# A change to a kernel

A Trainium2 kernel in raw Bass. Each change is traced through the code before it is run; then its result is given, and at the end why.

## The inputs

From the reference program:

~~~python
D_MODEL = 1024
BATCH = 1
SEQ = 512
DEPTH = 2
GRID_W = 64
CTX_LEN = 256
HEAD_DIM = 64
FOURIER_GROUPS = 4
FOURIER_GROUP_DIM = 64
FOURIER_WIDTH = FOURIER_GROUPS * FOURIER_GROUP_DIM
RET_HEADS = 4
RET_DK = 64
RET_DV = 64
RET_QK_WIDTH = RET_HEADS * RET_DK
RET_WIDTH = RET_HEADS * RET_DV
RET_CHUNK = 128
ATT_HEADS = 8
ATT_KV_HEADS = 2
ATT_GROUP = ATT_HEADS // ATT_KV_HEADS
ATT_WIDTH = ATT_HEADS * HEAD_DIM
ATT_KV_WIDTH = ATT_KV_HEADS * HEAD_DIM
WINDOW = 128
ATT_BLOCK = 128
KEY_SPAN = ATT_BLOCK + 2 * WINDOW
D_MIX = FOURIER_WIDTH + RET_WIDTH + ATT_WIDTH
D_FF = 2816
N_MOD = 9
ROPE_BASE = 10000.0
ROPE_AXIS_PAIRS = HEAD_DIM // 4
NORM_EPS = 1e-6
NEG_INF = -1e30
IN_SIZES = (FOURIER_WIDTH, RET_QK_WIDTH, RET_QK_WIDTH, RET_WIDTH, RET_WIDTH, ATT_WIDTH, ATT_KV_WIDTH, ATT_KV_WIDTH)
IN_OFFSETS = tuple(int(o) for o in np.cumsum(IN_SIZES)[:-1])
D_IN = int(sum(IN_SIZES))
kernel_name = 'hybrid_fourier_retention_swa_macaron_dit'
def setup_inputs(seed: int = 0) -> dict:
    key = jax.random.key(seed)
    ks = jax.random.split(key, 16)
    nrm = jax.random.normal
    f32 = jnp.float32
    x = nrm(ks[0], (BATCH, SEQ, D_MODEL), f32)
    c = nrm(ks[1], (BATCH, D_MODEL), f32)
    ctx = nrm(ks[2], (BATCH, CTX_LEN, D_MODEL), f32)
    c_ctx = nrm(ks[3], (D_MODEL,), f32)
    norm_w = 1.0 + 0.05 * nrm(ks[4], (DEPTH, 3, D_MODEL), f32)
    w_ada = nrm(ks[5], (DEPTH, D_MODEL, N_MOD * D_MODEL), f32) * (0.5 * D_MODEL ** -0.5)
    b_ada = 0.02 * nrm(ks[6], (DEPTH, N_MOD * D_MODEL), f32)
    ffn_w_in = nrm(ks[7], (DEPTH, 2, D_MODEL, 2 * D_FF), f32) * (D_MODEL ** -0.5)
    ffn_w_out = nrm(ks[8], (DEPTH, 2, D_FF, D_MODEL), f32) * (D_FF ** -0.5)
    w_in = nrm(ks[9], (DEPTH, D_MODEL, D_IN), f32) * (D_MODEL ** -0.5)
    w_o = nrm(ks[10], (DEPTH, D_MIX, D_MODEL), f32) * (D_MIX ** -0.5)
    base_logit = jnp.asarray(np.log(2.0 ** (5.0 + np.arange(RET_HEADS)) - 1.0).astype(np.float32))
    ret_decay = base_logit[None, None, :] + 0.1 * nrm(ks[11], (DEPTH, 2, RET_HEADS), f32)
    ret_gn_w = 1.0 + 0.05 * nrm(ks[12], (DEPTH, RET_WIDTH), f32)
    attn_sink = 0.5 * nrm(ks[13], (DEPTH, ATT_HEADS), f32)
    final_norm_w = 1.0 + 0.05 * nrm(ks[14], (D_MODEL,), f32)
    return {'x': x, 'c': c, 'ctx': ctx, 'c_ctx': c_ctx, 'norm_w': norm_w, 'w_ada': w_ada, 'b_ada': b_ada,
            'ffn_w_in': ffn_w_in, 'ffn_w_out': ffn_w_out, 'w_in': w_in, 'w_o': w_o, 'ret_decay': ret_decay,
            'ret_gn_w': ret_gn_w, 'attn_sink': attn_sink, 'final_norm_w': final_norm_w}
def setup_inputs(seed=0):
    import zlib
    import numpy as np
    out = dict(_drawn_inputs(seed))
    spreads = {}
    factors = {'ret_gn_w': 8.0, 'attn_sink': 44.893}
    for name, (base, spread) in spreads.items():
        noise = np.random.default_rng([zlib.crc32(name.encode()), seed]).standard_normal(out[name].shape)
        drawn = base * np.exp(spread * noise) if base else spread * noise
        out[name] = jnp.asarray(drawn.astype(out[name].dtype))
    for name, factor in factors.items():
        out[name] = (out[name] * factor).astype(out[name].dtype)
    return out
~~~

## The kernel

This version passes the check below. Parts that the changes do not touch are left out, as marked.

~~~python
import numpy as np
import concourse.bass as bass
from concourse import mybir
from contextlib import ExitStack
P = 128
D = 1024
KD = D // P
SEQ = 512
CTX = 256
TOK = SEQ + CTX
DEPTH = 2
DFF = 2816
HALF = DFF // P // 2
NMOD = 9
MT = NMOD * KD
HD = 64
RH = 4
# ... lines 18 to 24 stand in the diff
AQ_COL = 1280
KV_HEADS = 2
GROUP = AH // KV_HEADS
# ... lines 28 to 30 left out
ADA_PIECES = 4
ADA_TILES = 2 * KD
def constants():
# ... lines 34 to 40 left out
    ident = np.eye(P)
    block = np.kron(np.eye(2), np.full((HD, HD), 1.0 / HD))
    q, k = np.arange(P)[:, None], np.arange(P)[None]
# ... lines 44 to 52 stand in the diff
    t = np.arange(SEQ)
    pos = np.where((d // 32)[:, None] == 0, t[None] // HD, t[None] % HD).astype(np.float32)
    angle = (pos * inv[d % pairs][:, None]).astype(np.float32).astype(np.float64)
# ... lines 56 to 59 left out
def transformer(nc, x, c, ctx_in, c_ctx, norm_w, w_ada, b_ada, ffn_w_in, ffn_w_out, w_in, w_o,
# ... lines 61 to 67 left out
    with ctx:
        def sem(name):
            return ctx.enter_context(nc.semaphore(name))
# ... lines 71 to 76 left out
        at = nc.sbuf_base - total
# ... lines 78 to 80 left out
        a0, x0, m0 = start["ahi"], start["xhi"], start["m"]
        def place(name, shape, dt, offset):
            return nc.alloc_sbuf_tensor_at(name, shape, dt, offset=offset)
        def sb(name, shape, dt=f32):
            return ctx.enter_context(nc.sbuf_tensor(name, shape, dt))
        h = place("h", [P, KD, TOK], f32, start["h"])
        xhi = place("xhi", [P, KD, TOK], f32r, start["xhi"])
        xlo = place("xlo", [P, KD, TOK], f32r, start["xlo"])
# ... lines 89 to 93 left out
        ada = [place(f"ada{q}", [P, ADA_TILES // ADA_PIECES, 2 * P], f32, at) for q, at in enumerate(
# ... lines 95 to 106 left out
        t0 = a0 + WIN_TILES * TOK * 4
        z = place("z", [P, WIN_TILES, TOK], f32, a0)
        dft_sb = place("dft_sb", [P, 2, SEQ // P, SEQ], f32, t0)
# ... lines 110 to 124 stand in the diff
        ak_lo = [place(f"ak_lo{v}", [P, TOK], f32r, (zt[7], m0 + 4 * TOK * 4)[v]) for v in range(KV_HEADS)]
        aq_st = [[place(f"aq_st{b}{v}", [P, TOK], f32r, ((start["ada"], start["ada"] + TOK * 4), (zt[4], zt[5]))[b][v])
                  for v in range(KV_HEADS)] for b in range(2)]
        vatt = place("vatt", [P, TOK // P, P], f32, zt[0])
        prob = place("prob", [P, 2, 640], f32, t0 + 3072)
        probT = place("probT", [P, 2, 640], f32, t0 + 3072 + 5120)
        otok = place("otok", [P, 2, P], f32, t0 + 3072 + 10240)
# ... lines 132 to 140 stand in the diff
        ident = consts[:, 0:P]
        block = consts[:, P:2 * P]
# ... lines 143 to 149 stand in the diff
        cond = sb("cond", [P, KD, 32])
        cond2 = sb("cond2", [P, ADA_TILES])
        mod = sb("mod", [P, DEPTH * MT, 2])
        acol = sb("acol", [P, KD, 2])
        gcol = sb("gcol", [P, KD, 2])
        sink = sb("sink", [P, DEPTH * AH])
# ... lines 156 to 162 stand in the diff
        den = sb("den", [P, 4])
        rden = sb("rden", [P, 4])
        fstat = sb("fstat", [P, SEQ // P])
        pg = [ctx.enter_context(nc.psum_tensor(f"pg{i}", [P, 1024], f32)) for i in range(2)]
        pn = ctx.enter_context(nc.psum_tensor("pn", [P, 1024], f32))
        p67 = ctx.enter_context(nc.psum_tensor("p67", [P, 1024], f32))
        pa = [p67[:, 0:512], p67[:, 512:1024]]
# ... lines 170 to 213 left out
        s_f2 = [sem(f"f2_done{l}") for l in range(DEPTH)]
        s_yhi = [sem(f"y_hi{l}") for l in range(DEPTH)]
# ... lines 216 to 232 stand in the diff
        s_ql = [sem(f"att_queries_lo{l}") for l in range(DEPTH)]
        s_as = [sem(f"att_scores{l}") for l in range(DEPTH)]
# ... lines 235 to 243 left out
        s_dv = sem("dve_chain")
# ... lines 245 to 304 left out
        def ada_runs(i, n):
# ... lines 306 to 310 left out
            runs, at = [], 0
            if skip:
                runs, at = [(0, 1, None, l)], 1
            while at < min(count + skip, n):
# ... lines 315 to 317 left out
                at = end
# ... lines 319 to 323 left out
        ret_blocks = TOK // P
        def att_units(l):
            blocks = range(TOK // P if l < DEPTH - 1 else SEQ // P)
# ... lines 327 to 336 stand in the diff
            lo, hi = max(n - 1, 0), min(n + 1, SEQ // P - 1)
            return lo, hi - lo + 1
# ... lines 339 to 342 left out
        def _(sp):
# ... lines 344 to 349 left out
            sp.dma_start(consts[:, :], small).then_inc(s_const, 16)
            sp.dma_start(window_sb[:, :], window).then_inc(s_const, 16)
            for tt in range(TOK // P):
                src = x[0] if tt < SEQ // P else ctx_in[0]
                r = tt * P - (0 if tt < SEQ // P else SEQ)
                sp.dma_start(xtok[:, tt, :], src[r:r + P, :]).then_inc(s_x[tt // 2], 16)
# ... lines 356 to 376 left out
            for i, (kind, l, m, hf, units, kt) in enumerate(phases):
# ... lines 378 to 439 left out
                else:
                    with sp.Fori(0, units // 2) as j:
                        for s in range(2):
                            cols = ds(j * (2 * P) + s * P, P)
                            src = [w_o[l][0:512, cols].rearrange("(k p) n -> p k n", p=P)] + [
# ... lines 445 to 456 left out
        def _(pool):
            nc.gpsimd.memset(cond[:, :, :], 0.0).then_inc(s_ones, 1)
            nc.gpsimd.memset(eps[:, :], EPS).then_inc(s_ones, 1)
            nc.gpsimd.memset(ones[:, :], 1.0).then_inc(s_ones, 1)
            def low(out, src, high):
# ... lines 462 to 475 stand in the diff
                    for half in range(2):
                        low(ak_lo[v][HD * half:HD * half + HD, :], z[own, AK_T, :], ak_hi[v][own, :]
                            ).then_inc(s_kl[l], 1)
                for t in range(GROUP):
                    for v in range(KV_HEADS):
                        own, oth = slice(HD * v, HD * v + HD), slice(HD - HD * v, 2 * HD - HD * v)
                        st = aq_st[t % 2][v]
                        pool.wait_ge(s_qh[l], KV_HEADS * t + v + 1)
                        low(st[oth, 0:tq], z[own, AQ_T + t, 0:tq], st[own, 0:tq]).then_inc(s_ql[l], 1)
        @blk.tensor
        def _(pe):
            def split_product(s, kt, i, hi, lo, t, before):
                parts = [(0, SEQ)] + ([(SEQ, TOK)] if t == TOK else [])
                last = None
# ... lines 490 to 496 left out
                last.then_inc(s_unit[s], 1)
# ... lines 498 to 598 left out
            def mix(i, l):
# ... lines 600 to 604 left out
                for tt in range(nt):
                    if tt >= 2:
                        pe.wait_ge(s_pq[l][tt % 2], tt // 2)
                    for ft in range(2):
                        last = nc.tensor.matmul(pa[tt % 2][:, ft * 256:ft * 256 + 256],
                                                z[:, F_T + ft, tt * P:(tt + 1) * P], cs64, start=True, stop=True)
                    last.then_inc(s_f1[l], 1)
                for b in range(2):
                    pe.wait_ge(s_pq[l][b], nt // 2)
                pe.wait_ge(s_dft[l], 16)
                for ft in range(2):
                    dst = (pn, pg[0])[ft]
                    for tt in range(nt):
                        for cs in range(2):
                            w = pq[:, tt, ft * 256 + cs * P:ft * 256 + cs * P + P]
                            if tt < SEQ // P:
                                last = nc.tensor.matmul(dst[:, 0:SEQ], w, dft_sb[:, cs, tt],
                                                        start=(tt == 0 and cs == 0), stop=(tt == 3 and cs == 1))
                            else:
# ... lines 624 to 675 stand in the diff
                    lo, nk = local_keys(n)
                    if q >= 2:
                        pe.wait_ge(s_p[l], q - 1)
                    if q % pair_units(l) == 0:
                        pe.wait_ge(s_ql[l], KV_HEADS * (t + 1))
                    w = aq_st[t % 2][s][:, n * P:(n + 1) * P]
                    if nk:
                        c0 = SEQ - nk * P
                        sides = ([(c0, 0)] if n > 0 else []) + ([(SEQ - P, 1)] if n < SEQ // P - 1 else [])
                        for part_, (k, first_) in enumerate(((ak_hi, True), (ak_lo, False))):
                            nc.tensor.matmul(pg[q % 2][:, c0:SEQ], w, k[s][:, lo * P:(lo + nk) * P], start=first_,
                                             stop=False, skip_group_check=True)
                        for c, side in sides:
                            nc.tensor.matmul(pg[q % 2][:, c:c + P], ident_r[:, :], window_r[:, side], start=False,
                                             stop=(c, side) == sides[-1], skip_group_check=True)
# ... lines 691 to 708 stand in the diff
                    pe.wait_ge(s_p[l], q + 1)
# ... lines 710 to 712 left out
                    for j in range(nk + 2):
                        dst = j * P if j < nb else 512 + (j - nb) * P
                        last = nc.tensor.transpose(pn[:, dst:dst + P], prob[:, q % 2, j * P:(j + 1) * P], ident)
                    last.then_inc(s_pt[l], 1)
                def att_values(q):
                    n, t, s = units[q]
                    lo, nk = local_keys(n)
                    if q == 0:
                        pe.wait_ge(s_y[l], 4)
                    pe.wait_ge(s_ptc[l], q + 1)
                    pe.wait_ge(s_ptl[l], q + 1)
                    if s == 0 and q >= 4:
                        pe.wait_ge(s_y[l], 3 + q // 2)
# ... lines 726 to 730 left out
                    last.then_inc(s_av[l], 1)
# ... lines 732 to 797 left out
        def _(act):
            chain = [0]
            def link(ins):
                chain[0] += 1
                ins.then_inc(s_ac, 1)
                act.wait_ge(s_ac, chain[0])
# ... lines 804 to 885 left out
                    decays()
# ... lines 887 to 903 stand in the diff
                                           ).then_inc(s_kh[l], 1)
                def att_queries_hi(t, v):
# ... lines 906 to 917 stand in the diff
                nc.scalar.preload_act_table_set("natural_log_exp_and_others")
                for tt in range(0, nt, 2):
# ... lines 920 to 949 stand in the diff
                att_queries_hi(0, 1)
# ... lines 951 to 953 left out
                for q in range(len(units) + 4):
                    if q < len(units):
# ... lines 956 to 965 left out
                        nc.scalar.activation(prob[:, q % 2, 0:w], pg[q % 2][:, TOK - w:TOK], ACT.Exp,
                                             bias=negm[:, b], accum_out=den[:, b]).then_inc(s_p[l], 1)
# ... lines 968 to 975 left out
                    if q >= 4 and q % 2 == 0:
# ... lines 977 to 979 left out
                        nc.scalar.copy(xhi[:, 4 + t, n * P:(n + 1) * P], pa[pr % 2][:, P:2 * P]).then_inc(s_yhi[l], 1)
# ... lines 981 to 987 stand in the diff
                t = tokens(i)
# ... lines 989 to 992 left out
                if kind == "in":
                    def step(f, nxt, jn, b):
# ... lines 995 to 1000 left out
                        nc.scalar.activation(gate[:, 0:t], pg[0][:, 0:t], ACT.Silu).then_inc(s_free[0], 1)
# ... lines 1002 to 1048 left out
        def _(dve):
            chain = [0]
            def mark(ins):
                chain[0] += 1
                ins.then_inc(s_dv, 1)
                return chain[0]
            def link(ins):
                dve.wait_ge(s_dv, mark(ins))
# ... lines 1057 to 1087 left out
            def read_first(q):
# ... lines 1089 to 1096 left out
                nc.vector.scalar_tensor_tensor(acol[:, k], mod[:, KD + 2 * q:KD + 2 * q + 2], 1.0,
                                               vecs[:, k].unsqueeze(2).broadcast_to([P, 2, 2]),
                                               ALU.add, ALU.mult).then_inc(s_coef, 1)
            def decays():
                dve.wait_ge(s_vec, 16 * 3)
                link(nc.vector.tensor_scalar(lgt[:, 1], lg[:, :], -1.0, None, ALU.mult))
                nc.vector.tensor_tensor(lgt[:, 0], lg[:, :], lgt[:, 1], ALU.max).then_inc(s_lgd, 1)
# ... lines 1104 to 1109 left out
                link(nc.vector.reciprocal(lgt[:, 0], lgt[:, 0]))
                link(nc.vector.tensor_tensor(lgt[:, 2], lgt[:, 2], lgt[:, 0], ALU.mult))
# ... lines 1112 to 1119 stand in the diff
                    n = q * (ADA_TILES // ADA_PIECES) + a
                    if n == 0:
                        dve.wait_ge(s_fold, i + (t - ADA_FIRST) // 2)
                        ins = nc.vector.tensor_scalar(part[:, :], ada[q][:, a], cond2[:, 0:1], None, ALU.mult)
                    else:
                        dve.wait_ge(s_sum, sum_value(t, i) + n)
                        ins = nc.vector.scalar_tensor_tensor(part[:, :], ada[q][:, a], cond2[:, n:n + 1], part[:, :],
# ... lines 1127 to 1133 left out
            def coefficients(m):
                b = m // 3 * MT + (m % 3 * 3 + 1) * KD
                dve.wait_ge(s_mod, (b + KD) // 2)
                nc.vector.scalar_tensor_tensor(acol[:, :, :], mod[:, b:b + KD], 1.0,
                                               vecs[:, m * KD:(m + 1) * KD].unsqueeze(2).broadcast_to([P, KD, 2]),
                                               ALU.add, ALU.mult).then_inc(s_coef, 1)
# ... lines 1140 to 1172 left out
                def low(part_, k):
                    p0, p1 = norm_parts(m)[part_]
                    v = 1 if p0 >= SEQ else 0
                    dve.wait_ge(s_xh, xn_count(m, part_, k))
                    nc.vector.scalar_tensor_tensor(xlo[:, k, p0:p1], tnorm[:, k % 4, p0:p1],
                                                   mod[:, shift + k, v:v + 1], xhi[:, k, p0:p1].bitcast(f32),
                                                   ALU.add, ALU.subtract).then_inc(s_xn, 1)
# ... lines 1180 to 1208 left out
            def add_branch(i, s, j, n):
# ... lines 1210 to 1212 left out
                for v, (p0, p1) in enumerate([(0, SEQ)] + ([(SEQ, TOK)] if t == TOK else [])):
                    hv = h[:, col, p0:p1].rearrange("p o t -> p (o t)")
                    last = nc.vector.scalar_tensor_tensor(hv, pg[s][:, p0:p1], gcol[:, col, v:v + 1].rearrange(
                        "p o v -> p (o v)"), hv, ALU.mult, ALU.add)
                last.then_inc(s_free[s], 1)
            def y_low(l, k, src, p0, p1, hi_count):
                dve.wait_ge(s_yhi[l], hi_count)
                nc.vector.tensor_sub(xlo[:, k, p0:p1], src, xhi[:, k, p0:p1].bitcast(f32)).then_inc(s_y[l], 1)
# ... lines 1221 to 1257 stand in the diff
                        dve.wait_ge(s_rr[l], p + 1)
                        link(nc.vector.tensor_tensor(o, (pg[0], p67)[p][:, 0:tq], o, ALU.mult))
                    elif stage == 1:
                        link(nc.vector.scalar_tensor_tensor(o, o, vecs[:, 64 + 2 * l + p:65 + 2 * l + p],
                                                            z[:, RG_T + p, 0:tq], ALU.mult, ALU.mult))
                    elif stage == 2:
                        link(nc.vector.tensor_copy(xhi[:, 2 + p, 0:tq], o))
# ... lines 1265 to 1295 stand in the diff
                        for stage in range(4):
                            ret_post(1, stage)
# ... lines 1298 to 1305 left out
                    if pr is not None:
                        dve.wait_ge(s_p[l], 2 * pr + 2)
                        p = slice(pr % 2 * 2, pr % 2 * 2 + 2)
                        nc.vector.tensor_tensor(rden[:, p], den[:, p], esink[:, p], ALU.add).then_inc(s_den[l], 1)
                    if q + 1 < len(units):
                        dve.wait_ge(s_dv, max_done)
# ... lines 1312 to 1444 left out
~~~

## The check

Each version is built for the chip and then run in the instruction-level simulator with its race detector on. The run must end, and the outputs must be finite and agree with the reference within bounds. A version can fail by a data race, a semaphore race, a deadlock, NaN or inf, wrong values, a read of memory that it has not written, or a refusal by the build. The simulator fills memory that was never written with NaN and refuses most reads of bytes that still belong to an earlier tile.

## Change 1, to the kernel above

~~~diff
--- before.py
+++ after.py
@@ -18,7 +18,6 @@
 AH = 8
 EPS = 1e-6
 NEG = -1e30
-U_D = 896
 WIN_TILES = 16
 F_T, RQ_T, RK_T, RV_T, RG_T, AQ_T, AK_T, AV_T = 0, 2, 4, 6, 8, 10, 14, 15
 ROPE_TILES = [2, 3, 4, 5, 10, 11, 12, 13, 14]
@@ -44,9 +43,10 @@
     small = np.concatenate([
         ident, block, ident - block,
         np.block([[c64, z], [z, c64]]), np.block([[s64, z], [z, s64]]),
-        np.tile(np.eye(32)[:, :2], (4, 1)), np.repeat(np.eye(2), HD, axis=0)], axis=1)
+        np.tile(np.eye(32)[:, :2], (4, 1)), np.repeat(np.eye(2), HD, axis=0),
+        np.where(q < HD, k + 1, P - k), P - 1 - q, q], axis=1)
     window = np.concatenate([np.where(k >= q, 0.0, NEG), np.where(k <= q, 0.0, NEG)], axis=1)
-    dist = (np.arange(U_D)[None] - 384.0) - np.arange(P)[:, None]
+    dist = k - q
     pairs = HD // 4
     inv = np.float32(10000.0) ** (-np.arange(pairs, dtype=np.float32) / np.float32(pairs))
     d = np.arange(P) % HD
@@ -110,15 +110,15 @@
         rope_sb = place("rope_sb", [P, 2, SEQ], f32, m0)
         swapped = place("swapped", [P, SEQ], f32, m0 + 2 * SEQ * 4)
         pq = place("pq", [P, TOK // P, 4 * P], f32, m0)
-        strips = [place(f"strips{hd}", [P, U_D + 640], f32, at) for hd, at in enumerate(
-            (x0 + 2 * TOK * 4, start["xlo"] + 2 * TOK * 4, t0, t0 + (U_D + 640) * 4))]
-        strip_b = place("strip_b", [P, 640], f32, x0 + 5 * TOK * 4)
         vret = place("vret", [P, TOK // P, 2 * P], f32, m0)
-        sdec = place("sdec", [P, 2, TOK], f32, m0 + 2 * TOK * 4)
-        y4 = [start["xlo"] + k * TOK * 4 for k in range(4, 8)] + [x0 + k * TOK * 4 for k in (6, 7)]
-        rk_st = [place(f"rk_st{b}", [P, TOK], f32r, y4[3 * b]) for b in range(2)]
-        rq_hi = [place(f"rq_hi{b}", [P, TOK], f32r, y4[3 * b + 1]) for b in range(2)]
-        rq_lo = [place(f"rq_lo{b}", [P, TOK], f32r, y4[3 * b + 2]) for b in range(2)]
+        xlo0 = start["xlo"]
+        kdk = place("kdk", [P, TOK // P, RH, 2, HD], f32, xlo0 + 4 * TOK * 4)
+        qd = [place(f"qd{hd}", [P, TOK], f32, x0 + k * TOK * 4) for hd, k in enumerate((2, 3, 6, 7))]
+        qdt = place("qdt", [P, RH, P], f32, start["ada"] + 2 * TOK * 4)
+        cross = place("cross", [P, TOK // P, RH * HD], f32, m0 + 2 * TOK * 4)
+        state = place("state", [P, 5, RH * HD], f32, t0 + 3072)
+        stmp = place("stmp", [P, RH * HD], f32, t0 + 3072 + 5120)
+        sdec = [place(f"sdec{b}", [P, 2, P], f32, t0 + at) for b, at in enumerate((0, 1024, 2048, 14336))]
         osq = place("osq", [P, 2, TOK], f32, x0 + 4 * TOK * 4)
         zt = [a0 + k * TOK * 4 for k in range(WIN_TILES)]
         ak_hi = [place(f"ak_hi{v}", [P, TOK], f32r, (zt[1], zt[6])[v]) for v in range(KV_HEADS)]
@@ -132,9 +132,11 @@
         wfin = place("wfin", [P, D], f32, x0)
         osb = place("osb", [P, 2, D], f32, x0 + D * 4)
         junk = place("junk", [P, D], f32, x0 + 3 * D * 4)
-        consts = sb("consts", [P, 5 * P + 4])
+        consts = sb("consts", [P, 6 * P + 6])
         fold = consts[:, 5 * P:5 * P + 2]
         halves = consts[:, 5 * P + 2:5 * P + 4]
+        qpos = consts[:, 5 * P + 4:6 * P + 4]
+        kpos = consts[:, 6 * P + 4:6 * P + 6]
         ident_r = sb("ident_r", [P, P], f32r)
         window_r = sb("window_r", [P, 2, P], f32r)
         part = sb("part", [P, 2 * P])
@@ -143,7 +145,10 @@
         center = consts[:, 2 * P:3 * P]
         cs64 = consts[:, 3 * P:5 * P]
         ones = sb("ones", [P, P])
-        dist_sb = sb("dist_sb", [P, U_D])
+        dist_sb = sb("dist_sb", [P, P])
+        dec = sb("dec", [P, RH, P])
+        kdec = sb("kdec", [P, RH, 2])
+        sdk = sb("sdk", [P, RH])
         eps = sb("eps", [P, 1])
         bias = sb("bias", [P, DEPTH * MT])
         vecs = sb("vecs", [P, 76])
@@ -156,7 +161,7 @@
         lg = sb("lg", [P, DEPTH * 2 * RH])
         lgt = sb("lgt", [P, 3, DEPTH * 2 * RH])
         nlg = sb("nlg", [P, DEPTH * 2 * RH])
-        lgb = sb("lgb", [P, 2, DEPTH * 2 * RH])
+        lgq = sb("lgq", [P, DEPTH, RH])
         mx = sb("mx", [P, 4])
         negm = sb("negm", [P, 4])
         esink = sb("esink", [P, 4])
@@ -216,17 +221,23 @@
         s_y = [sem(f"y_ready{l}") for l in range(DEPTH)]
         s_vt = [sem(f"vret_done{l}") for l in range(DEPTH)]
         s_v = [sem(f"vret_ready{l}") for l in range(DEPTH)]
-        s_st = [sem(f"strip_args{l}") for l in range(DEPTH)]
-        s_se = [sem(f"strip_exp{l}") for l in range(DEPTH)]
-        s_sr = [sem(f"strip_ready{l}") for l in range(DEPTH)]
+        s_da = sem("decay_args")
+        s_de = sem("decay_exps")
+        s_dr = sem("decay_table")
+        s_kd = sem("key_decays")
+        s_qc = [sem(f"ret_queries_copied{l}") for l in range(DEPTH)]
+        s_qd = [sem(f"ret_queries_decayed{l}") for l in range(DEPTH)]
+        s_va = sem("vatt_ready")
+        s_avt = sem("vatt_transposed")
+        s_kv = [sem(f"chunk_kv{l}") for l in range(DEPTH)]
+        s_st = [sem(f"state_ready{l}") for l in range(DEPTH)]
+        s_cr = [sem(f"cross_ready{l}") for l in range(DEPTH)]
         s_s = [sem(f"ret_scores{l}") for l in range(DEPTH)]
         s_sd = [sem(f"ret_decayed{l}") for l in range(DEPTH)]
         s_pv = [sem(f"ret_pv{l}") for l in range(DEPTH)]
         s_osq = [sem(f"ret_squares{l}") for l in range(DEPTH)]
         s_var = [sem(f"ret_var{l}") for l in range(DEPTH)]
         s_rr = [sem(f"ret_rstd{l}") for l in range(DEPTH)]
-        s_rh = [sem(f"ret_stacks_hi{l}") for l in range(DEPTH)]
-        s_rl = [sem(f"ret_stacks_lo{l}") for l in range(DEPTH)]
         s_kh = [sem(f"att_keys_hi{l}") for l in range(DEPTH)]
         s_kl = [sem(f"att_keys_lo{l}") for l in range(DEPTH)]
         s_qh = [sem(f"att_queries_hi{l}") for l in range(DEPTH)]
@@ -327,10 +338,14 @@
             return [(n, t, s) for t in range(GROUP) for n in blocks for s in range(KV_HEADS)]
         def pair_units(l):
             return len(att_units(l)) // GROUP
-        ret_steps = [(hd, jt) for hd in range(RH) for jt in range(TOK // P)]
-        ret_turns = [("scores", r) for r in range(15)] + [("variance", 0)] + [
-            ("scores", r) for r in range(15, len(ret_steps))] + [("variance", 1)]
-        RET_POST = 20
+        turn_order = [4, 5, 0, 3, 1, 2]
+        fwd, bwd = [4, 5, 0, 1, 2, 3], [5, 4, 3, 2, 1, 0]
+        def ret_turns(l):
+            order = [4, 5, 1, 2, 0, 3] if l < DEPTH - 1 else [1, 2, 0, 3]
+            return [(p, tt) for p in range(RH // 2) for tt in order]
+        def cross_count(l, tt):
+            step = max(fwd.index(tt), bwd.index(tt))
+            return 2 * step if l < DEPTH - 1 else 2 * (step - 1)
         def local_keys(n):
             if n >= SEQ // P:
                 return 0, 0
@@ -462,14 +477,15 @@
                 return nc.gpsimd.tensor_tensor(out, src, high.bitcast(f32), ALU.subtract)
             for l in range(DEPTH):
                 tq = TOK if l < DEPTH - 1 else SEQ
-                for hd in range(RH):
-                    b = hd % 2
-                    own, oth = slice(HD * b, HD * b + HD), slice(HD - HD * b, 2 * HD - HD * b)
-                    k, q = z[own, RK_T + hd // 2, :], z[own, RQ_T + hd // 2, 0:tq]
-                    pool.wait_ge(s_rh[l], hd + 1)
-                    low(rk_st[b][oth, :], k, rk_st[b][own, :]).then_inc(s_rl[l], 1)
-                    low(rq_lo[b][own, 0:tq], q, rq_hi[b][own, 0:tq]).then_inc(s_rl[l], 1)
-                    low(rq_lo[b][oth, 0:tq], q, rq_hi[b][own, 0:tq]).then_inc(s_rl[l], 1)
+                if l < DEPTH - 1:
+                    pool.wait_ge(s_f2[l], 2)
+                    nc.gpsimd.memset(cross[0:HD, fwd[0]], 0.0)
+                    nc.gpsimd.memset(cross[HD:P, bwd[0]], 0.0)
+                for s in range(5):
+                    pool.wait_ge(s_st[l], s + 1)
+                    for own, tt in ((slice(0, HD), fwd[s + 1]), (slice(HD, P), bwd[s + 1])):
+                        if tt * P < tq:
+                            nc.gpsimd.tensor_copy(cross[own, tt], state[own, s]).then_inc(s_cr[l], 1)
                 for v in range(KV_HEADS):
                     own = slice(HD * v, HD * v + HD)
                     pool.wait_ge(s_kh[l], 2 * v + 2)
@@ -624,52 +640,64 @@
                                 last = nc.tensor.matmul(dst[:, SEQ:TOK], w, dft_sb[:, cs, tt - 4, 0:SEQ:2],
                                                         start=(tt == 4 and cs == 0), stop=(tt == 5 and cs == 1))
                     last.then_inc(s_f2[l], 1)
-                for tt in range(ret_blocks):
-                    if tt >= 2:
-                        pe.wait_ge(s_v[l], tt - 1)
+                def block_transposes(a):
+                    tt = turn_order[a]
+                    if a >= 2:
+                        pe.wait_ge(s_v[l], a - 1)
                     for v in range(2):
-                        nc.tensor.matmul(pa[tt % 2][:, v * P:(v + 1) * P], z[:, RV_T + v, tt * P:(tt + 1) * P],
+                        nc.tensor.matmul(pa[a % 2][:, v * P:(v + 1) * P], z[:, RV_T + v, tt * P:(tt + 1) * P],
                                          center, start=True, stop=True)
-                    nc.tensor.transpose(pa[tt % 2][:, 2 * P:3 * P], z[:, AV_T, tt * P:(tt + 1) * P], ident
-                                        ).then_inc(s_vt[l], 1)
-                pe.wait_ge(s_v[l], ret_blocks)
-                pe.wait_ge(s_y[l], 2)
-                spare = [pg[1], pn]
-                def free_slot(turn):
-                    what, r = ret_turns[turn - 2]
-                    pe.wait_ge(s_sd[l] if what == "scores" else s_rr[l], r + 1)
-                def scores(turn, r):
-                    hd, jt = ret_steps[r]
-                    b = hd % 2
-                    if turn >= 2:
-                        free_slot(turn)
-                    if jt == 0:
-                        pe.wait_ge(s_rl[l], 3 * (hd + 1))
-                    kT = rk_st[b][:, jt * P:(jt + 1) * P]
-                    for p0, p1 in [(0, SEQ)] + ([(SEQ, TOK)] if jt >= SEQ // P and tq == TOK else []):
-                        nc.tensor.matmul(spare[turn % 2][:, p0:p1], kT, rq_hi[b][:, p0:p1], start=True, stop=False)
-                        last = nc.tensor.matmul(spare[turn % 2][:, p0:p1], kT, rq_lo[b][:, p0:p1],
-                                                start=False, stop=True)
+                    for v in range(2):
+                        last = nc.tensor.transpose(pa[a % 2][:, (v + 2) * P:(v + 3) * P],
+                                                   z[:, RK_T + v, tt * P:(tt + 1) * P], ident)
+                    last.then_inc(s_vt[l], 1)
+                def value_transposes():
+                    pe.wait_ge(s_y[l], 1)
+                    for tt in range(ret_blocks):
+                        last = nc.tensor.transpose(pn[:, tt * P:(tt + 1) * P], z[:, AV_T, tt * P:(tt + 1) * P], ident)
+                    last.then_inc(s_avt, 1)
+                def chunk_kv(s):
+                    pe.wait_ge(s_v[l], max(turn_order.index(fwd[s]), turn_order.index(bwd[s])) + 1)
+                    if s == 0:
+                        pe.wait_ge(s_va, l + 1)
+                    else:
+                        pe.wait_ge(s_st[l], s - 1)
+                    for dr, tt in enumerate((fwd[s], bwd[s])):
+                        for hd in range(RH):
+                            at = s % 2 * 512 + hd * HD
+                            last = nc.tensor.matmul(pn[HD * dr:HD * dr + HD, at:at + HD], kdk[:, tt, hd, dr],
+                                                    vret[:, tt, hd * HD:(hd + 1) * HD], start=True, stop=True)
+                    last.then_inc(s_kv[l], 1)
+                turns = ret_turns(l)
+                def scores(r):
+                    p, tt = turns[r]
+                    if r:
+                        pe.wait_ge(s_sd[l], r)
+                    for b in range(2):
+                        own, at = slice(HD * b, HD * b + HD), 512 * b
+                        last = nc.tensor.matmul(pg[1][:, at:at + P], z[own, RK_T + p, tt * P:(tt + 1) * P],
+                                                z[own, RQ_T + p, tt * P:(tt + 1) * P], start=True, stop=True)
                     last.then_inc(s_s[l], 1)
-                def variance(turn, p):
-                    free_slot(turn)
+                def values(r):
+                    p, tt = turns[r]
+                    pe.wait_ge(s_sd[l], r + 1)
+                    pe.wait_ge(s_qd[l], 2 * p + 2)
+                    pe.wait_ge(s_cr[l], cross_count(l, tt))
+                    for b in range(2):
+                        hd = 2 * p + b
+                        o = (pg[0], p67)[p][HD * b:HD * b + HD, tt * P:(tt + 1) * P]
+                        nc.tensor.matmul(o, vret[:, tt, hd * HD:(hd + 1) * HD], sdec[r % 4][:, b],
+                                         start=True, stop=False)
+                        last = nc.tensor.matmul(o, cross[:, tt, hd * HD:(hd + 1) * HD],
+                                                qd[hd][:, tt * P:(tt + 1) * P], start=False, stop=True)
+                    last.then_inc(s_pv[l], 1)
+                def variance(p):
                     pe.wait_ge(s_osq[l], p + 1)
+                    if p:
+                        pe.wait_ge(s_rr[l], p)
                     for p0, p1 in [(0, SEQ)] + ([(SEQ, TOK)] if tq == TOK else []):
-                        last = nc.tensor.matmul(spare[turn % 2][:, p0:p1], block, osq[:, p, p0:p1],
-                                                start=True, stop=True)
+                        last = nc.tensor.matmul(pn[:, p0:p1], block, osq[:, p, p0:p1], start=True, stop=True)
                     last.then_inc(s_var[l], 1)
-                def values(r):
-                    hd, jt = ret_steps[r]
-                    p0 = HD * (hd % 2)
-                    pe.wait_ge(s_sd[l], r + 1)
-                    o = (pg[0], p67)[hd // 2]
-                    w = vret[:, jt, hd * HD:(hd + 1) * HD]
-                    last = nc.tensor.matmul(o[p0:p0 + HD, 0:SEQ], w, sdec[:, r % 2, 0:SEQ],
-                                            start=(jt == 0), stop=(jt == ret_blocks - 1))
-                    if jt >= SEQ // P and tq == TOK:
-                        last = nc.tensor.matmul(o[p0:p0 + HD, SEQ:TOK], w, sdec[:, r % 2, SEQ:TOK],
-                                                start=(jt == SEQ // P), stop=(jt == ret_blocks - 1))
-                    last.then_inc(s_pv[l], 1)
                 units = att_units(l)
                 def att_scores(q):
                     n, t, s = units[q]
@@ -691,18 +719,28 @@
                     nc.tensor.matmul(pg[q % 2][:, SEQ:TOK], w, ak_hi[s][:, SEQ:TOK], start=True, stop=False)
                     nc.tensor.matmul(pg[q % 2][:, SEQ:TOK], w, ak_lo[s][:, SEQ:TOK], start=False, stop=True
                                      ).then_inc(s_as[l], 1)
-                for turn, (what, r) in enumerate(ret_turns):
-                    if what == "variance":
-                        if r == 1:
-                            values(len(ret_steps) - 1)
-                            pe.wait_ge(s_y[l], 3)
-                            pe.wait_ge(s_kl[l], 2 * KV_HEADS)
-                            att_scores(0)
-                        variance(turn, r)
-                    else:
-                        scores(turn, r)
-                        if r:
-                            values(r - 1)
+                for a in range(ret_blocks):
+                    block_transposes(a)
+                    if a == 1:
+                        value_transposes()
+                    if 2 <= a < 4:
+                        chunk_kv(a - 2)
+                chunk_kv(2)
+                scores(0)
+                chunk_kv(3)
+                chunk_kv(4)
+                pe.wait_ge(s_y[l], 2)
+                for r in range(len(turns)):
+                    if r + 1 < len(turns):
+                        scores(r + 1)
+                    values(r)
+                    if r == nt + 1:
+                        pe.wait_ge(s_st[l], 5)
+                        variance(0)
+                pe.wait_ge(s_y[l], 3)
+                pe.wait_ge(s_kl[l], 2 * KV_HEADS)
+                att_scores(0)
+                variance(1)
                 def att_transpose(q):
                     n, t, s = units[q]
                     nk, nb = local_keys(n)[1], max(local_keys(n)[1], 1)
@@ -887,17 +925,13 @@
             def mix(i, l):
                 nt = TOK // P if l < DEPTH - 1 else SEQ // P
                 tq = nt * P
-                def ret_hi(hd):
+                def query_copies(hd):
                     b = hd % 2
-                    own, oth = slice(HD * b, HD * b + HD), slice(HD - HD * b, 2 * HD - HD * b)
-                    k, q = z[own, RK_T + hd // 2, :], z[own, RQ_T + hd // 2, 0:tq]
-                    if hd >= 2:
-                        act.wait_ge(s_s[l], ret_blocks * (hd - 1))
-                    nc.scalar.copy(rk_st[b][own, :], k)
-                    nc.scalar.copy(rq_hi[b][own, 0:tq], q)
-                    nc.scalar.copy(rq_hi[b][oth, 0:tq], q).then_inc(s_rh[l], 1)
+                    for half in range(2):
+                        last = nc.scalar.copy(qd[hd][HD * half:HD * half + HD, 0:tq],
+                                              z[HD * b:HD * b + HD, RQ_T + hd // 2, 0:tq])
+                    last.then_inc(s_qc[l], 1)
                 def att_keys_hi():
-                    act.wait_ge(s_vt[l], ret_blocks)
                     for v in range(KV_HEADS):
                         for half in range(2):
                             nc.scalar.copy(ak_hi[v][HD * half:HD * half + HD, :], z[HD * v:HD * v + HD, AK_T, :]
@@ -906,12 +940,11 @@
                     own = slice(HD * v, HD * v + HD)
                     nc.scalar.copy(aq_st[t % 2][v][own, 0:tq], z[own, AQ_T + t, 0:tq]).then_inc(s_qh[l], 1)
                 def squares(p):
-                    act.wait_ge(s_pv[l], 2 * ret_blocks * (p + 1))
+                    act.wait_ge(s_pv[l], nt * (p + 1))
                     nc.scalar.activation(osq[:, p, 0:tq], (pg[0], p67)[p][:, 0:tq], ACT.Square).then_inc(s_osq[l], 1)
                 def ret_rstd(p):
                     act.wait_ge(s_var[l], p + 1)
-                    src = (pg[1], pn)[ret_turns.index(("variance", p)) % 2]
-                    link(nc.scalar.activation(osq[:, p, 0:tq], src[:, 0:tq], ACT.Ln, bias=eps[:, :]))
+                    link(nc.scalar.activation(osq[:, p, 0:tq], pn[:, 0:tq], ACT.Ln, bias=eps[:, :]))
                     nc.scalar.activation(osq[:, p, 0:tq], osq[:, p, 0:tq], ACT.Exp, scale=-0.5).then_inc(s_rr[l], 1)
                 act.wait_ge(s_zr[l], len(ROPE_TILES))
                 act.wait_ge(s_unit[1], pair0(i) + WIN_TILES // 2)
@@ -920,30 +953,25 @@
                     act.wait_ge(s_f1[l], tt + 1)
                     length = SEQ if tt < SEQ // P else CTX
                     nc.scalar.mul(pq[:, tt], pa[0], float((length * HD) ** -0.5)).then_inc(s_pq[l][0], 1)
-                ret_hi(0)
-                ret_hi(1)
-                def strip(hd):
-                    b = l * 2 * RH + hd
-                    act.wait_ge(s_st[l], hd + 1)
-                    if hd:
-                        act.wait_ge(s_sr[l], hd)
-                    nc.scalar.activation(strips[hd][:, 0:U_D], strips[hd][:, 0:U_D], ACT.Exp)
-                    nc.scalar.activation(strips[hd][:, U_D:], dist_sb[:, 256:U_D], ACT.Exp,
-                                         bias=lgb[:, 0, b:b + 1], scale=lg[:, b:b + 1])
-                    nc.scalar.activation(strip_b[:, :], dist_sb[:, 256:U_D], ACT.Exp,
-                                         bias=lgb[:, 1, b + RH:b + RH + 1], scale=nlg[:, b + RH:b + RH + 1]
-                                         ).then_inc(s_se[l], 1)
-                strip(0)
+                for dr in range(2):
+                    b = (2 * l + dr) * RH
+                    nc.scalar.activation(kdec[:, :, dr], lg[:, b:b + RH], ACT.Exp, scale=kpos[:, dr:dr + 1])
+                nc.scalar.activation(sdk[:, :], lgq[:, l], ACT.Exp, scale=float(P)).then_inc(s_kd, 1)
+                for hd in range(RH):
+                    nc.scalar.activation(qdt[:, hd], qpos, ACT.Exp, scale=lgq[:, l, hd:hd + 1])
+                query_copies(0)
+                act.wait_ge(s_da, l + 1)
+                nc.scalar.activation(dec[:, :, :], dec[:, :, :], ACT.Exp).then_inc(s_de, 1)
+                for hd in range(1, RH):
+                    query_copies(hd)
                 for ft in range(2):
                     act.wait_ge(s_f2[l], ft + 1)
                     nc.scalar.copy(xhi[:, ft, 0:tq], (pn, pg[0])[ft][:, 0:tq]).then_inc(s_yhi[l], 1)
-                    if ft == 0:
-                        strip(1)
+                act.wait_ge(s_avt, l + 1)
+                nc.scalar.copy(vatt[:, 0:4].rearrange("p a b -> p (a b)"), pn[:, 0:SEQ])
+                nc.scalar.copy(vatt[:, 4:6].rearrange("p a b -> p (a b)"), pn[:, SEQ:TOK]).then_inc(s_va, 1)
+                act.wait_ge(s_vt[l], ret_blocks)
                 att_keys_hi()
-                strip(2)
-                ret_hi(2)
-                strip(3)
-                ret_hi(3)
                 squares(0)
                 ret_rstd(0)
                 att_queries_hi(0, 0)
@@ -981,7 +1009,7 @@
                     at = q % pair_units(l) - 2
                     if q // pair_units(l) + 1 < GROUP and 0 <= at < KV_HEADS:
                         if q == 2:
-                            act.wait_ge(s_rl[l], 3 * RH)
+                            act.wait_ge(s_s[l], len(ret_turns(l)))
                         act.wait_ge(s_as[l], q)
                         att_queries_hi(q // pair_units(l) + 1, at)
             for i, (kind, l, m, hf, units, kt) in enumerate(phases):
@@ -1112,8 +1140,10 @@
                 link(nc.vector.tensor_tensor(lgt[:, 2], lgt[:, 2], lgt[:, 1], ALU.mult))
                 link(nc.vector.scalar_tensor_tensor(lg[:, :], lg[:, :], 0.0, lgt[:, 2], ALU.min, ALU.subtract))
                 link(nc.vector.tensor_scalar(nlg[:, :], lg[:, :], -1.0, None, ALU.mult))
-                link(nc.vector.tensor_scalar(lgb[:, 0], lg[:, :], float(CTX), None, ALU.mult))
-                link(nc.vector.tensor_scalar(lgb[:, 1], lg[:, :], float(SEQ), None, ALU.mult))
+                for l in range(DEPTH):
+                    for dr in range(2):
+                        own, b = slice(HD * dr, HD * dr + HD), (2 * l + dr) * RH
+                        link(nc.vector.tensor_copy(lgq[own, l], lg[own, b:b + RH]))
             def sum_ada(t, i, q):
                 dve.wait_ge(s_ada[q], i * 32 + (16 * (t - ADA_FIRST) + 32))
                 for a in range(ADA_TILES // ADA_PIECES):
@@ -1221,37 +1251,69 @@
             def mix(i, l):
                 nt = TOK // P if l < DEPTH - 1 else SEQ // P
                 tq = nt * P
-                def strip_slopes(hd):
-                    b = l * 2 * RH + hd
-                    link(nc.vector.tensor_scalar(strips[hd][:, 0:U_D], dist_sb[:, :], nlg[:, b + RH:b + RH + 1],
-                                                 None, ALU.mult))
-                def strip_args(hd):
-                    b = l * 2 * RH + hd
-                    nc.vector.scalar_tensor_tensor(strips[hd][:, 0:U_D], dist_sb[:, :], lg[:, b:b + 1],
-                                                   strips[hd][:, 0:U_D], ALU.mult, ALU.min).then_inc(s_st[l], 1)
-                def strip_sum(hd):
-                    dve.wait_ge(s_se[l], hd + 1)
-                    nc.vector.tensor_tensor(strips[hd][:, 384:512], strips[hd][:, 384:512], ident, ALU.add)
-                    nc.vector.tensor_tensor(strips[hd][:, U_D:], strips[hd][:, U_D:], strip_b[:, :], ALU.add
-                                            ).then_inc(s_sr[l], 1)
+                def decay_args():
+                    for hd in range(RH):
+                        b = (2 * l + 1) * RH + hd
+                        done = mark(nc.vector.tensor_scalar(dec[:, hd], dist_sb[:, :], nlg[:, b:b + 1], None, ALU.mult))
+                    dve.wait_ge(s_dv, done)
+                    for hd in range(RH):
+                        b = 2 * l * RH + hd
+                        last = nc.vector.scalar_tensor_tensor(dec[:, hd], dist_sb[:, :], lg[:, b:b + 1], dec[:, hd],
+                                                              ALU.mult, ALU.min)
+                    last.then_inc(s_da, 1)
+                def query_decay(hd):
+                    dve.wait_ge(s_qc[l], hd + 1)
+                    q = qd[hd][:, 0:tq].rearrange("p (c t) -> p c t", t=P)
+                    nc.vector.tensor_tensor(q, q, qdt[:, hd].unsqueeze(1).broadcast_to([P, nt, P]), ALU.mult
+                                            ).then_inc(s_qd[l], 1)
+                def decay_table():
+                    dve.wait_ge(s_de, l + 1)
+                    nc.vector.tensor_tensor(dec[:, :, :], dec[:, :, :],
+                                            ident.unsqueeze(1).broadcast_to([P, RH, P]), ALU.add).then_inc(s_dr, 1)
+                def block_copies(a):
+                    tt = turn_order[a]
+                    dve.wait_ge(s_vt[l], a + 1)
+                    nc.vector.tensor_copy(vret[:, tt], pa[a % 2][:, 0:256])
+                    if a == 0:
+                        dve.wait_ge(s_kd, l + 1)
+                    kT = pa[a % 2][:, 256:512].rearrange("p (h d) -> p h d", h=RH)
+                    nc.vector.tensor_tensor(kdk[:, tt], kT.unsqueeze(2).broadcast_to([P, RH, 2, HD]),
+                                            kdec[:, :, :].unsqueeze(3).broadcast_to([P, RH, 2, HD]), ALU.mult
+                                            ).then_inc(s_v[l], 1)
+                def next_state(s):
+                    new = state[:, s]
+                    kv = pn[:, s % 2 * 512:s % 2 * 512 + 256]
+                    if s:
+                        dve.wait_ge(s_st[l], s)
+                        old = state[:, s - 1].rearrange("p (h d) -> p h d", h=RH)
+                        link(nc.vector.tensor_tensor(stmp[:, :].rearrange("p (h d) -> p h d", h=RH), old,
+                                                     sdk[:, :].unsqueeze(2).broadcast_to([P, RH, HD]), ALU.mult))
+                    dve.wait_ge(s_kv[l], s + 1)
+                    if s:
+                        nc.vector.tensor_tensor(new, kv, stmp[:, :], ALU.add).then_inc(s_st[l], 1)
+                    else:
+                        nc.vector.tensor_copy(new, kv).then_inc(s_st[l], 1)
+                turns = ret_turns(l)
+                def decayed(r):
+                    p, tt = turns[r]
+                    dve.wait_ge(s_s[l], r + 1)
+                    if r >= 4:
+                        dve.wait_ge(s_pv[l], r - 3)
+                    src = pg[1][:, :].rearrange("p (b c) -> p b c", b=2)[:, :, 0:P]
+                    nc.vector.tensor_tensor(sdec[r % 4][:, :, :], src, dec[:, 2 * p:2 * p + 2], ALU.mult
+                                            ).then_inc(s_sd[l], 1)
                 for tt in range(1, nt, 2):
                     dve.wait_ge(s_f1[l], tt + 1)
                     length = SEQ if tt < SEQ // P else CTX
                     nc.vector.tensor_scalar(pq[:, tt], pa[1], float((length * HD) ** -0.5), None, ALU.mult
                                             ).then_inc(s_pq[l][1], 1)
-                strip_slopes(0)
-                strip_args(0)
-                strip_slopes(1)
-                strip_args(1)
-                strip_sum(0)
+                decay_args()
+                query_decay(0)
+                decay_table()
+                for hd in range(1, RH):
+                    query_decay(hd)
                 for ft in range(2):
                     y_low(l, ft, (pn, pg[0])[ft][:, 0:tq], 0, tq, ft + 1)
-                    if ft == 0:
-                        strip_sum(1)
-                for tt in range(ret_blocks):
-                    dve.wait_ge(s_vt[l], tt + 1)
-                    nc.vector.tensor_copy(vret[:, tt], pa[tt % 2][:, 0:256])
-                    nc.vector.tensor_copy(vatt[:, tt], pa[tt % 2][:, 256:384]).then_inc(s_v[l], 1)
                 def ret_post(p, stage):
                     o = osq[:, p, 0:tq]
                     if stage == 0:
@@ -1265,31 +1327,23 @@
                     else:
                         nc.vector.tensor_sub(xlo[:, 2 + p, 0:tq], o, xhi[:, 2 + p, 0:tq].bitcast(f32)
                                              ).then_inc(s_y[l], 1)
-                for hd in range(RH):
-                    dve.wait_ge(s_sr[l], hd + 1)
-                    for jt in range(ret_blocks):
-                        r = hd * ret_blocks + jt
-                        src = (pg[1], pn)[ret_turns.index(("scores", r)) % 2]
-                        dve.wait_ge(s_s[l], r + 1)
-                        if r >= 2:
-                            dve.wait_ge(s_pv[l], r - 1)
-                        if jt < SEQ // P:
-                            g = strips[hd][:, 384 - jt * P:384 - jt * P + SEQ]
-                        else:
-                            c0 = U_D + P * (1 - (jt - 4))
-                            g = strips[hd][:, c0:c0 + SEQ]
-                            if tq == TOK:
-                                g0 = 384 - (jt - 4) * P
-                                nc.vector.tensor_tensor(sdec[:, r % 2, SEQ:TOK], src[:, SEQ:TOK],
-                                                        strips[hd][:, g0:g0 + CTX], ALU.mult)
-                        nc.vector.tensor_tensor(sdec[:, r % 2, 0:SEQ], src[:, 0:SEQ], g, ALU.mult
-                                                ).then_inc(s_sd[l], 1)
-                        if hd == 0 and jt < 4:
-                            (strip_slopes, strip_args)[jt % 2](2 + jt // 2)
-                        if hd == 1 and jt in (0, 4):
-                            strip_sum(2 + jt // 4)
-                        if RET_POST <= r < RET_POST + 4:
-                            ret_post(0, r - RET_POST)
+                for a in range(3):
+                    block_copies(a)
+                next_state(0)
+                block_copies(3)
+                next_state(1)
+                block_copies(4)
+                block_copies(5)
+                next_state(2)
+                dve.wait_ge(s_dr, l + 1)
+                decayed(0)
+                next_state(3)
+                next_state(4)
+                for r in range(1, len(turns)):
+                    decayed(r)
+                    if r >= len(turns) - 2:
+                        for stage in range(2):
+                            ret_post(0, 2 * (r - len(turns) + 2) + stage)
                 units = att_units(l)
                 for q in range(-1, len(units) + 3):
                     if q == 1:
~~~

### Trace

1. Hunks in order.
- Constants: `U_D` goes, `small` gains 130 columns, `dist = k - q`.
- Placements: strips and `rk/rq` stacks go. `kdk`, `qd`, `qdt`, `cross`, `state`, `stmp` and four `sdec` come.
- Small tiles: `consts`, `dist_sb`, `dec`, `kdec`, `sdk`, `lgq`.
- Semaphores: 10 go, 16 come. Turn tables are redefined.
- Pool: the low stacks become `cross` memsets and copies.
- PE: `block_transposes`, `value_transposes`, `chunk_kv`, `scores`, `values`, `variance` on pa, pn, pg, p67.
- ACT: `kdec`, `sdk`, `qdt`, `query_copies`, `dec`, `vatt`; a later wait moves to `s_s`.
- DVE: `lgq`, decay, state and block routines.

2. Widths. `small` is 640+2+2+128+2 = 774, and `6 * P + 6` = 774. `qpos` is 644:772 and `kpos` is 772:774. `dist` is 128x128, as is `dist_sb`. It is now an integer array, but the old one was float64, so a cast to float32 already had to exist. Small tiles: -3072 for dist, +520, +2048, about +50, -96. The total shrinks.

3. Bytes from t0: `sdec` 0..3072, `state` 3072..8192, `stmp` 8192..9216, `sdec3` 14336..15360. `dft_sb` is last read before `s_f2`, and kv matmuls follow it on PE, so the `state` writes are ordered. `prob` (3072..8192) covers `state`. Its first write follows `att_scores(0)`, behind `values`, whose `cross_count` reached 10 (8 in layer 1), so Pool has read the last state. `otok` ends at 14336, where `sdec3` begins.

4. `kdk` is 6*4*2*64*4 = 12288 bytes, exactly xlo tiles 4..7. `qd` takes xhi tiles 2,3,6,7 and `osq` tiles 4,5. Does `tensor_copy(xhi[:, 2 + p...])` overwrite a live `qd`? Tile 2 is `qd[0]`, used only with p=0. `ret_post(0)` waits `s_rr`, behind `squares(0)` and `s_pv >= nt`, hence all p=0 values. Tile 3 at p=1 comes later still. Closed.

5. `qdt` lies at ada+6144..8192. The tuple placing the ada pieces and their loads is left out. ACT writes after `act.wait_ge(s_zr[l], ...)`, and `aq_st[0]` ends at 6144, so nothing printed overlaps it in time.

6. `cross` is m0+6144..12288, the second half of `pq`; `vret` is m0..6144. The layer 0 memsets wait `s_f2 >= 2`, after the last `pq` read. Layer 1 copies wait `s_st`, which follows PE's kv matmuls, after its Fourier work. The memsets carry no increment. Do they reach PE? The `s_cr` copies at s=0 cover partitions 0:64 and 64:128, the same cores. The Trainium skill's GPSIMD Engine Reference says each core finishes its share of N before N+1 and completion needs all cores, so `s_cr >= 2` covers them.

7. `s_cr` counts. Layer 0: two per s, and `2 * step` matches. Layer 1: s=0 targets 5 and 4, both skipped; then 2,4,6,8. For tt=1, max(3,4)=4 gives 6, reached after s=3, where `cross` backward block 1 is written. For tt=0, 8. Correct.

8. PE start. Blocks a=0,1 write pa after `s_pq` drains it. `value_transposes` waits `s_y >= 1`; that subtraction itself waited `s_yhi`, so both readers of pn are done. `chunk_kv(0)` waits `s_v >= 2` and `s_va`. `chunk_kv(1)` writes pn's other bank, and `s_va` covers both copies. `chunk_kv(2)` waits `s_v >= 4`, `s_st >= 1`; (3): 6 and 2; (4): 6 and 3. Each bank is read before reuse.

9. Deadlock? DVE: `decay_args` feeds `s_da`; ACT has issued `query_copies(0)` before waiting, then gives `s_de`. Next the four query decays, `y_low`, block copies 0..2 (PE a=2 needs `s_v >= 1`), and `next_state(0)` needing `chunk_kv(0)`, issued before PE a=3. Block 3, `next_state(1)`, blocks 4,5 and `next_state(2)` need `chunk_kv(2)`, which needs only `s_st >= 1`. `decayed(0)` needs `scores(0)`, issued before `chunk_kv(3)`. `next_state(3)` and (4) follow. ACT's `vatt` copy needs `s_avt`, issued before PE's a=2. No cycle.

10. Turns. `scores(r)` waits `s_sd >= r`, freeing pg[1]. b=0 and b=1 use different row tiles, and the PSUM page warns against these sharing a bank; columns 0 and 512 are separate banks. `sdec[r % 4]` at r=4 waits `s_pv >= 1`; at r=11 it waits 8, freeing turn 7. In `values`, start clears a bank's bits per quadrant, but earlier column groups are complete and the second matmul follows at once, so its columns' bits are set. pg[0] is free by `s_y >= 2`, and p67 by `s_v >= 6`.

11. Variance. At r=nt+1 PE waits `s_st >= 5`, so pn is read out. `variance(1)` waits `s_rr >= 1`. `ret_post(0)` starts at r=10 (layer 1: r=6). PE's variance needs only `s_sd` 8 (or 6), already given. `att_scores(0)` on pg[0] waits `s_y >= 3`. Closed.

12. Reuse of z. `vatt` is tile 0, read by Fourier only. `ak_hi[1]` is tile 6 and `ak_lo[0]` tile 7, behind `s_vt >= 6` or `s_kh`. `aq_st[1]` is tiles 4,5 (RK), behind `s_s >= len(ret_turns(l))`, after all scores. Query tiles 2,3 are not overwritten.

13. Same-engine reads. `decay_args` waits `done`, `stmp` is linked, and `state[s-1]` is read after `s_st >= s`. The dec table is read after `s_dr`. `qdt` is written on ACT before the increment of `s_qc`, and ACT is FIFO. `kdec` is behind `s_kd`. Is `lgq` ready when ACT reads it? Its DVE writes are linked; the call place and the `s_zr` increment are left out. `lg` is written in the same chain.

14. Arithmetic. Forward key weight 127-q and query weight k+1 give the true distance, and backward q with 128-k likewise. The old bias `CTX` puts context before the sequence, matching fwd [4,5,0..3]. The old `SEQ` bias puts context after it, matching bwd [5,4,3..0]. Context queries see only blocks 4,5, and cross zeros sit at forward 4, backward 5. `min` of the slopes is never positive, and ident adds the second diagonal. Head order in 256:512 is 0,1,2,3. `sdk` is exp(128*lg) per direction.

15. Operands. The `kdk` product has three free dims, matching the 3-D patterns the Trainium skill names for tensor_tensor, and one PSUM input. Pool touches SBUF only. kv outputs begin at partitions 0 and 64, legal column tiles.

16. Nothing found fails. The riskiest new access is the reuse of pn by transposes, kv and variance, closed by `pe.wait_ge(s_st[l], 5)` and the `s_va` wait. The remainder is `qdt` in the ada region and the `lgq` timing, whose deciding lines are left out. The forecast is a pass.

Verdict before the run: it passes the check (chance of passing: 82 in 100).

### Result

The version passed the check. It also gave the right result on a Trainium2 chip.

## Why change 1 passed

A near version failed with a data race:

~~~text
PsumBankConflict: PSUM bank conflict (core 0): PE WRITE(pg1) and the earlier PE WRITE(pg1) both use PSUM bank 2, partitions 0-31, and nothing orders them: the earlier instruction is PE instruction #4178 and engine PE is only synchronized with PE instructions through #4153. PSUM collision: two Tensor Engine matmuls from different row tiles (stationary operands at SBUF partitions 0 and 64, tiling mode 64x128) write the same PSUM bank quadrant (partitions 0-127 and 0-127) without ordering. The PE array runs different row tiles of one tiling mode concurrently; on trn2 this is NRT error 1004 (PSUM_COLLISION) at 4 or more fp32 columns per matmul and silently wrong sums at 1-2 columns.
[cut]
~~~

From that version to this one:

~~~diff
--- before.py
+++ after.py
@@ -672,8 +672,8 @@
                 def scores(r):
                     p, tt = turns[r]
-                    if r >= 2:
-                        pe.wait_ge(s_sd[l], r - 1)
+                    if r:
+                        pe.wait_ge(s_sd[l], r)
                     for b in range(2):
-                        own, at = slice(HD * b, HD * b + HD), 512 * (r % 2) + b * P
+                        own, at = slice(HD * b, HD * b + HD), 512 * b
                         last = nc.tensor.matmul(pg[1][:, at:at + P], z[own, RK_T + p, tt * P:(tt + 1) * P],
                                                 z[own, RQ_T + p, tt * P:(tt + 1) * P], start=True, stop=True)
@@ -728,10 +728,9 @@
                 chunk_kv(2)
                 scores(0)
-                scores(1)
                 chunk_kv(3)
                 chunk_kv(4)
                 pe.wait_ge(s_y[l], 2)
                 for r in range(len(turns)):
-                    if 2 <= r + 1 < len(turns):
+                    if r + 1 < len(turns):
                         scores(r + 1)
                     values(r)
@@ -1301,5 +1300,5 @@
                     if r >= 4:
                         dve.wait_ge(s_pv[l], r - 3)
-                    src = pg[1][:, r % 2 * 512:r % 2 * 512 + 256].rearrange("p (b c) -> p b c", b=2)
+                    src = pg[1][:, :].rearrange("p (b c) -> p b c", b=2)[:, :, 0:P]
                     nc.vector.tensor_tensor(sdec[r % 4][:, :, :], src, dec[:, 2 * p:2 * p + 2], ALU.mult
                                             ).then_inc(s_sd[l], 1)
@@ -1340,7 +1339,6 @@
                 decayed(0)
                 next_state(3)
-                decayed(1)
                 next_state(4)
-                for r in range(2, len(turns)):
+                for r in range(1, len(turns)):
                     decayed(r)
                     if r >= len(turns) - 2:
~~~

The easiest place to break was the pair of score matmuls in one turn. `own = slice(HD * b, HD * b + HD)` gives them stationary operands at SBUF partitions 0 and 64, so they use two row tiles with nothing between them on PE.

The rule is on the PSUM page of the Trainium skill and in the message: different row tiles of one tiling mode must not write one PSUM bank quadrant unordered. This version holds because `own, at = slice(HD * b, HD * b + HD), 512 * b` puts the halves in separate 2 KiB banks of `pg[1]`. `if r: pe.wait_ge(s_sd[l], r)` then holds each later turn until DVE has read both banks.

The near version used `512 * (r % 2) + b * P`, so both halves of a turn shared one bank, at columns 0 and 128 for even r. Its message reports PE against PE on pg1, bank 2, partitions 0-31, with stationary operands at partitions 0 and 64. It names no source lines; the pair is likely b = 0 and b = 1 of an even turn. The DVE view `[:, :, 0:P]` follows the new layout, and one turn in flight replaces two.

The near version on a chip: not run. The message gives error 1004 there.

The trace in hindsight. The forecast was right. Step 10 decided it: it raised the two row tiles and closed them with "columns 0 and 512 are separate banks", the property the near version lacked. Step 16 ranked the reuse of pn as riskiest instead.

Step 9 is false in "needs only `s_st >= 1`": `chunk_kv(2)` also waits `s_v` at 4, as step 8 says. Step 11 is false in "needs only `s_sd` 8 (or 6)": `variance(0)` also waits `s_osq` at 1, and `s_st` at 5 before it. Neither wait closes a cycle.

Steps 5 and 13 rested on left-out lines, for `qdt` in the ada region and for when `lgq` is written. The pass reports no fault at either.

To carry over. When a change issues K=64 matmuls of one tiling mode from SBUF partitions 0 and 64 back to back and their outputs share a partition quadrant, compute the PSUM bank of each output from its column offset: without ordering, the two row tiles then need separate banks, since disjoint columns of one bank quadrant still conflict.
